# A change to a kernel

A Trainium2 kernel in raw Bass. Each change is traced through the code before it is run; then its result is given, and at the end why.

## The inputs

From the reference program:

~~~python
D_MODEL = 1024
BATCH = 1
SEQ = 1024
DEPTH = 1
EPS = 1e-6
POOL_WINDOWS = (2, 4, 8, 16)
POOL_GROUP = D_MODEL // 8
POOL_WIDTH = len(POOL_WINDOWS) * POOL_GROUP
DIL_PAIRS = ((128, 1), (512, 4), (2048, 16))
DIL_HEADS_PER_GROUP = 4
DIL_HEADS = len(DIL_PAIRS) * DIL_HEADS_PER_GROUP
DIL_HEAD_DIM = 64
DIL_QKV_WIDTH = DIL_HEADS * DIL_HEAD_DIM
DIL_OUT_WIDTH = DIL_HEADS_PER_GROUP * DIL_HEAD_DIM
REL_BUCKETS = 32
REL_MAX_DIST = 2048
SB_HEADS = 4
SB_HEAD_DIM = 128
SB_WIDTH = SB_HEADS * SB_HEAD_DIM
SB_BLOCK = 128
S5_WIDTH = D_MODEL // 2
S5_CH = 16
S5_GROUPS = S5_WIDTH // S5_CH
S5_STATE = 64
FFN_HIDDEN = ((8 * D_MODEL + 3 * 256 - 1) // (3 * 256)) * 256
N_BRANCHES = 4
IN_WIDTH = POOL_WIDTH + 3 * DIL_QKV_WIDTH + 3 * SB_WIDTH + S5_WIDTH
BRANCH_WIDTHS = (POOL_WIDTH, DIL_OUT_WIDTH, SB_WIDTH, S5_WIDTH)
BRANCH_WIDTH = sum(BRANCH_WIDTHS)
DN_HEAD_DIM = 128
DN_WIDTH = D_MODEL // 2
DN_HEADS = DN_WIDTH // DN_HEAD_DIM
SHORT_CONV = 4
GLA_VAL_DIM = 128
def setup_inputs(seed=0):
    out = dict(first_inputs(seed))
    for name, value in second_inputs(seed + 1).items():
        if name != "x":
            out[name + "_2"] = value
    return out
def setup_inputs(seed=0):
    import zlib
    import numpy as np
    out = dict(_drawn_inputs(seed))
    spreads = {}
    factors = {'pool_scale': 3.018,
     's5_a_re': 200.0,
     's5_a_im': 62.72,
     's5_log_dt': 64.0,
     's5_b_re': 64.0,
     's5_b_im': 64.0,
     's5_c_re': 64.0,
     's5_c_im': 64.0,
     'ffn_norm_g': 2.955}
    for name, (base, spread) in spreads.items():
        noise = np.random.default_rng([zlib.crc32(name.encode()), seed]).standard_normal(out[name].shape)
        drawn = base * np.exp(spread * noise) if base else spread * noise
        out[name] = jnp.asarray(drawn.astype(out[name].dtype))
    for name, factor in factors.items():
        out[name] = (out[name] * factor).astype(out[name].dtype)
    return out
~~~

## The kernel

This version passes the check below. Parts that the changes do not touch are left out, as marked.

~~~python
import math
import numpy as np
import concourse.bass as bass
from concourse import mybir
from concourse.alu_op_type import AluOpType as ALU
F32 = mybir.dt.float32
F32R = mybir.dt.float32r
I32 = mybir.dt.int32
ACT = mybir.ActivationFunctionType
AXX = mybir.AxisListType.X
T = 1024
NEG = -1.0e30
# ... lines 13 to 33 left out
def shape_constants():
# ... lines 35 to 55 left out
    for g, d in enumerate(DILS):
# ... lines 57 to 59 left out
            pen[:, g, dist + 127] = 0.0
    c["hot"] = np.concatenate([hot.reshape(32, 1152), np.zeros((96, 1152), np.float32)])
    c["pen"] = pen.reshape(128, 1152)[0:4]
    blk = np.where(i[:, None] // 64 == i[None, :] // 64, 0.0, NEG).astype(np.float32)
# ... lines 64 to 69 stand in the diff
        for ft in fts:
# ... lines 71 to 77 stand in the diff
            if ft:
                plan.append((f"w_br{b}", ft - 1, 0, kt))
    tiles("w_in", range(34, 38), 8)
    tiles("w_gate", [24], 8)
    tiles("w_glu", [x for i in range(4) for x in (i, i + 4)], 4)
    merge(3, 4)
    tiles("w_in", range(0, 4), 8)
    merge(0, 4)
# ... lines 86 to 94 stand in the diff
    for n in FFN_CUT:
        tiles("w_up", [x for i in range(k0, k0 + n) for x in (i, i + 22)], 8)
        tiles("w_down", range(8), n, k0)
        k0 += n
    tiles("w_in2", [28], 8)
    for hp in range(2):
        for h in (2 * hp, 2 * hp + 1):
            tiles("w_in2", [h, 4 + h, 8 + h, 12 + h], 8)
    for hp in range(2):
        tiles("w_in2", [16 + hp, 18 + hp], 8)
        tiles("w_in2", [20 + 2 * hp, 21 + 2 * hp, 24 + 2 * hp, 25 + 2 * hp], 8)
    tiles("w_o", range(8), 8)
# ... lines 107 to 114 left out
TB = 4 * T
# ... lines 116 to 154 left out
class Signals:
# ... lines 156 to 168 left out
    def give(self, kind, *which):
        return self.count(kind, which, 1)
    def land(self, kind, *which):
        return self.count(kind, which, 16)
# ... lines 173 to 175 left out
    def then_inc(self, *a):
        return self
    def activation(self, *a, **k):
        return self
# ... lines 180 to 183 left out
    def dma_start(self, *a, **k):
        return self
# ... lines 186 to 209 left out
class Engine:
    def __init__(self, e, signals, own):
        self.e, self.signals, self.own, self.n, self.past, self.products = e, signals, own, 0, {}, 0
    def wait_ge(self, kind, *which):
        if (kind, which) == (self.own, (0,)):
            return
        name, value = self.signals.at(kind, which)
        if value > self.past.get(name, 0):
            self.e.wait_ge(self.signals.sems[name], value)
            self.past[name] = value
# ... lines 220 to 225 left out
    def next_product(self, name, ft, k0=0):
# ... lines 227 to 241 left out
    def of(self, name):
        return self.aps[self.place[name]]
def build(nc, A, out, scr, spill, bsc):
    from contextlib import ExitStack
    ctx = ExitStack()
    with ctx:
        sig = Signals(lambda kind: ctx.enter_context(nc.semaphore(kind)))
        give, land = sig.give, sig.land
        named = [0]
        def mem(name, addr, shape, dt=F32):
            named[0] += 1
            h = nc.alloc_sbuf_tensor_at(f"{name}_{named[0]}", list(shape), dt, offset=addr)
            return h[tuple(slice(None) for _ in shape)]
        def tile(name, addr, dt=F32):
            return mem(name, addr, [128, T], dt)
# ... lines 257 to 259 left out
        psum = Pairs(pairs)
# ... lines 261 to 274 left out
        XH = [mem("xhi", base0, [128, 8, T], F32R), mem("xlo", base0 + 8 * TB, [128, 8, T], F32R)]
        heap = base0 + 16 * TB
        y_at = heap + 8 * TB
        work_at = heap + 16 * TB
        Y = [mem("yhi", y_at, [128, 4, T], F32R), mem("ylo", y_at + 4 * TB, [128, 4, T], F32R)]
        merged = mem("merged", heap, [128, 8, T])
# ... lines 281 to 285 left out
        def load_weights(sp, i):
# ... lines 287 to 289 left out
            sp.e.dma_start(raws[i % RING][:, 0:kt, :], A[name][ft, :, k0:k0 + kt, :]).then_inc(*land(f"w_raw{i % RING}", i))
        def weights_hi(act, i):
            kt = PLAN[i][3]
            act.wait_ge(f"w_raw{i % RING}", i)
            if i >= RING:
                act.wait_ge("prod", i - RING)
# ... lines 296 to 301 left out
        def begin_sp(sp, name, ft, k0=0):
            i = sp.next_product(name, ft, k0)
            if 1 <= i and i + 5 < len(PLAN):
                load_weights(sp, i + 5)
            return i
        def begin_act(act, name, ft, k0=0):
            i = act.next_product(name, ft, k0)
            if 1 <= i and i + 2 < len(PLAN):
                weights_hi(act, i + 2)
            return i
        def begin_dve(dve, name, ft, k0=0):
            i = dve.next_product(name, ft, k0)
            if 1 <= i and i + 2 < len(PLAN):
                weights_lo(dve, i + 2)
            return i
        dense = [0, 1, 2]
        def product_steps(pe, ring, name, ft, xs, *until, k0=0, order=None):
            i = pe.next_product(name, ft, k0)
            s, kt = i % RING, PLAN[i][3]
            assert kt == len(xs)
            ps = psum.take(pe, ring, i, *until)
            pe.wait_ge("w_lo", i)
            ins = None
            for at, k in enumerate(order or range(kt)):
                hi, lo, ready = xs[k]
                pe.wait_ge(*ready)
                for n, (w, x) in enumerate(((whis, hi), (whis, lo), (wlos, hi))):
                    for h in range(2):
                        ins = pe.e.matmul(ps[:, h * 512:(h + 1) * 512], w[s][:, k, :], x[:, h * 512:(h + 1) * 512],
                                          start=(at == 0 and n == 0), stop=(at == kt - 1 and n == 2))
                if at == kt - 1:
                    ins.then_inc(*give("prod", i))
                yield
        def product(*args, **kw):
            for _ in product_steps(*args, **kw):
                pass
# ... lines 338 to 357 left out
        def drive(gens):
            gens = list(gens)
            while gens:
                for g in list(gens):
                    try:
                        next(g)
                    except StopIteration:
                        gens.remove(g)
# ... lines 366 to 369 left out
        def input_sp(sp):
            sp.e.dma_start(V, A["vecs"]).then_inc(*land("c_vecs"))
            sp.e.dma_start(ident, A["c_ident"]).then_inc(*land("c_ident"))
            sp.e.dma_start(BC.rearrange("p a b c -> p a (b c)"), A["s5bc"]).then_inc(*land("c_s5bc"))
            sp.e.dma_start(cpos, A["c_tpos"][:, 0:128]).then_inc(*land("c_pos"))
            for k in range(8):
                sp.e.dma_start(X[:, k, :], A["xT"][:, k, :]).then_inc(*land(f"lane{k}", "x"))
# ... lines 377 to 416 left out
        XN = [(XH[0][:, k, :], XH[1][:, k, :], ("xn_lo", k)) for k in range(8)]
# ... lines 418 to 560 left out
        def s5_sp(sp):
            begin_sp(sp, "w_in", 34)
            begin_sp(sp, "w_in", 35)
            sp.e.dma_start(hot, A["c_hot"]).then_inc(*land("c_hot"))
            sp.e.dma_start(pen, A["c_pen"]).then_inc(*land("c_pen"))
            sp.e.dma_start(relb, A["rel_bias"]).then_inc(*land("c_relb"))
            sp.wait_ge("bias_row", 2)
            sp.e.dma_start(bsc, brow).then_inc(*land("bsc"))
            sp.wait_ge("s5_ks", 1, 1)
            sp.wait_ge("s5_mzero")
            for q in range(8):
                sp.e.dma_start(Mk[16 * q:16 * q + 16, :, 16 * q:128], Ks[:, :, 0:128 - 16 * q]).then_inc(*land("s5_mk", q))
# ... lines 573 to 582 left out
        def s5_pe(pe):
            ring = [0, 1]
# ... lines 585 to 655 left out
        def s5_act(act):
            def u_tile(f):
                i = begin_act(act, "w_in", 34 + f)
                act.wait_ge("prod", i)
# ... lines 660 to 668 left out
            for hf in range(2):
# ... lines 670 to 681 left out
                else:
                    i = begin_act(act, "w_gate", 24)
                    act.wait_ge("prod", i)
                    act.e.activation(g_early, psum.of(i), ACT.Sigmoid).then_inc(*give("gate", 3, 0))
# ... lines 686 to 701 left out
            for f in range(4):
                begin_act(act, "w_glu", f)
                i = begin_act(act, "w_glu", f + 4)
                act.wait_ge("prod", i)
                if f >= 2:
                    act.wait_ge("glu", f - 2)
                act.e.activation(sgl[f % 2], psum.of(i), ACT.Sigmoid).then_inc(*give("glu_sig", f))
            for f in range(4):
                act.wait_ge("glu", f)
                hi_of(act, Y[0][:, f, :], U[:, f, :], "ys5_hi", f)
        def s5_dve(dve):
# ... lines 713 to 812 left out
            for f in range(4):
                i = begin_dve(dve, "w_glu", f)
                dve.wait_ge("prod", i)
# ... lines 816 to 820 left out
                dve.e.tensor_tensor(U[:, f, :], U[:, f, :], sgl[f % 2], ALU.mult).then_inc(*give("glu", f))
# ... lines 822 to 826 left out
        COND = {0: cond_tiles(work_at), 2: cond_tiles(work_at), 4: cond_tiles(work_at + 2 * TB)}
        def cond_sp(sp, j0):
            adr, _ = COND[j0]
            def load(i):
                j, k = j0 + i // 8, i % 8
                if i >= 3:
                    sp.wait_ge("ada", j0, i - 3)
                sp.e.dma_start(adr[i % 3], A["w_ada"][k, :, j * T:(j + 1) * T]).then_inc(*land(f"adr{i % 3}", j0, i))
            load(0)
            load(1)
            for i in range(16):
                yield
                if i + 2 < 16:
                    load(i + 2)
                if i % 8 == 7:
                    yield
                    yield
# ... lines 844 to 866 left out
        def cond_pe(pe, j0):
            _, ada = COND[j0]
# ... lines 869 to 879 left out
        SG = {3: [sgl[0], sgl[1]], 0: None, 1: None, 2: None}
        BEFORE = {0: 3, 1: 0, 2: 1}
        KT = {3: 4, 0: 4, 1: 2, 2: 4}
        def gate_buffer(b, ft):
            if b == 3:
                return g_early if ft == 0 else SG[3][(ft - 1) % 2]
# ... lines 886 to 892 stand in the diff
                if ft < 7:
                    gate(ft + 1)
                if ft == 0 and branch:
                    branch(pe)
                next(beside, None)
                product(pe, dense, f"w_br{b}", ft, ys, ("merged", 3, ft) if b == 3 else ("br", b, ft))
                next(beside, None)
                next(beside, None)
            for _ in beside:
# ... lines 902 to 907 stand in the diff
                    act.wait_ge("merged", b, ft - 2)
                else:
                    act.wait_ge(*clear)
                act.e.activation(gate_buffer(b, ft), psum.of(i), ACT.Sigmoid).then_inc(*give("gate", b, ft))
            if b != 3:
                gate(0)
            for ft in range(8):
                if ft < 7:
                    gate(ft + 1)
                if ft == 0 and branch:
                    branch(act)
                begin_act(act, f"w_br{b}", ft)
                if done:
# ... lines 921 to 927 stand in the diff
                if ft < 7:
                    gate(ft + 1)
                if ft == 0 and branch:
                    branch(dve)
                next(beside, None)
# ... lines 933 to 939 stand in the diff
                    dve.e.tensor_tensor(g, psum.of(i), g, ALU.mult).then_inc(*give("br", b, ft))
                    dve.wait_ge("br", b, ft)
                    dve.wait_ge("merged", BEFORE[b], ft)
                    dve.e.tensor_tensor(merged[:, ft, :], merged[:, ft, :], g, ALU.add).then_inc(*give("merged", b, ft))
                next(beside, None)
                next(beside, None)
                if done:
# ... lines 947 to 958 stand in the diff
                begin_sp(sp, f"w_br{b}", ft)
                next(beside, None)
# ... lines 961 to 966 stand in the diff
        psets = [[mem("pool", work_at + 2304 + (3 * a + b) * 4160, [128, PADW + T]) for b in range(3)] for a in range(2)]
        pool_top = work_at + 2304 + 6 * 4160
        SG[0] = [tile("sg", pool_top + n * TB) for n in range(2)]
        YPOOL = [(Y[0][:, f, :], Y[1][:, f, :], ("yp_lo", f)) for f in range(4)]
        def window_tiles(g):
            u, s, s2 = psets[g % 2]
            src, dst = u, s
            for _ in range(g + 1):
                src, dst = dst, (s2 if dst is s else s)
            return u, s, s2, src, dst
        def pool_sp(sp):
            sp.wait_ge("merged", 3, 7)
            sp.wait_ge("mod", 1)
            sp.e.dma_start(cnt, A["c_cnt"]).then_inc(*land("c_cnt"))
            sp.e.dma_start(pw, A["pool_w"]).then_inc(*land("c_pw"))
# ... lines 982 to 997 left out
        def pool_act(act):
            act.wait_ge("merged", 3, 7)
            act.wait_ge("mod", 1)
            for g in range(4):
                i = begin_act(act, "w_in", g)
                act.wait_ge("prod", i)
# ... lines 1004 to 1014 left out
        def pool_dve(dve):
            dve.wait_ge("merged", 3, 7)
# ... lines 1017 to 1020 left out
            for g in range(4):
                w = 2 << g
                begin_dve(dve, "w_in", g)
                u, s, s2, _, _ = window_tiles(g)
# ... lines 1025 to 1029 left out
                while step < w:
                    if step > 1:
                        dve.wait_ge(*dve.last)
                    dve.e.tensor_tensor(dst[:, PADW:], src[:, PADW:], src[:, PADW - step:PADW + T - step], ALU.add).then_inc(*dve.step())
# ... lines 1034 to 1047 left out
        def pool_rest_sp(sp):
            sp.wait_ge("yp_lo", 3)
        blkm = mem("blk", y_at, [128, 128])
        dbias = mem("dbias", y_at + 512, [128, 4, 256])
# ... lines 1052 to 1057 stand in the diff
        dstat = [mem("dstat", y_at + 66048 + 64 * n, [128, 8]) for n in range(3)]
        dO = [mem("dO", y_at + 66240 + 1088 * n, [128, 264]) for n in range(4)]
        def dil_width(g, blk):
            full = (g == 0 and blk > 0) or (g == 1 and blk % 2 == 1)
# ... lines 1062 to 1073 left out
        def dil_sp(sp):
            sp.wait_ge("merged", 0, 7)
            sp.wait_ge("mod", 3)
            sp.e.dma_start(blkm, A["c_blk"]).then_inc(*land("c_blk"))
            def queries(g):
                for ft in (4 + 2 * g, 5 + 2 * g):
                    begin_sp(sp, "w_in", ft)
                    for _ in range(8):
                        yield
            for g in range(3):
# ... lines 1084 to 1086 left out
                for n, h in enumerate(HN_):
                    src = bass.AP(tensor=bsc.tensor, offset=bsc.offset + (h * 3 + g) * 384, ap=[[1, 128], [1, 256]])
                    sp.e.dma_start(dbias[:, n, :], src).then_inc(*land(f"dbias{n}", g))
                if g == 0:
# ... lines 1091 to 1097 stand in the diff
                        next(side, None)
                    if i >= 3:
                        u = 8 * g + i - 3
                        sp.wait_ge("dil_oc", u)
                        sp.wait_ge("dil_e", u, 3)
                        for x, (to, of) in enumerate(dil_stores(g, i - 3)):
                            sp.e.dma_start(to, of).then_inc(*land(f"dil_st{u % 4}{x}", u))
                for _ in side:
                    pass
        def dil_pe(pe):
            side_ring, s_ring, t_ring, o_ring = [0], [3], [1], [2]
            def queries(ring, g):
                for n, ft in enumerate((4 + 2 * g, 5 + 2 * g)):
                    yield from product_steps(pe, ring, "w_in", ft, XN, ("dil_q", g, n))
# ... lines 1112 to 1134 left out
            def outs(g, blk):
# ... lines 1136 to 1141 left out
                for n, h in enumerate(HN_):
# ... lines 1143 to 1145 left out
                ins.then_inc(*give("dil_o", u))
            for g in range(3):
                if g == 0:
                    drive([queries(dense, 0)])
                for n in range(2):
                    product(pe, dense, "w_in", 10 + 2 * g + n, XN, ("dil_k", g, n))
                for n in range(2):
                    product(pe, dense, "w_in", 16 + 2 * g + n, XN, ("dil_v", g, n))
# ... lines 1154 to 1160 stand in the diff
                        next(side, None)
                    if i < 8:
                        scores(g, i)
# ... lines 1164 to 1167 left out
                for _ in side:
                    pass
        def dil_act(act):
            def queries(g):
                for n, ft in enumerate((4 + 2 * g, 5 + 2 * g)):
                    i = begin_act(act, "w_in", ft)
                    for _ in range(7):
                        yield
                    act.wait_ge("prod", i)
                    if g == 2:
                        act.wait_ge("dil_o", 7)
                    act.e.copy(Qs[g % 2][:, n, :].rearrange("p (r l) -> p l r", r=DILS[g]),
                               psum.of(i).rearrange("p (l r) -> p l r", r=DILS[g])).then_inc(*give("dil_q", g, n))
                    yield
# ... lines 1182 to 1191 left out
            def values(g, blk):
# ... lines 1193 to 1196 left out
                if u >= 2:
                    act.wait_ge("dil_o", u - 2)
                act.e.copy(dP[u % 2][:, :, 0:nk, :], tv[:, :, 0:nk, :]).then_inc(*give("dil_p", u))
            act.wait_ge("merged", 0, 7)
            act.wait_ge("mod", 3)
            for g in range(3):
                if g == 0:
                    drive([queries(0)])
                for n in range(4):
                    i = begin_act(act, "w_in", (10, 11, 16, 17)[n] + 2 * g)
                    act.wait_ge("prod", i)
                    if g:
# ... lines 1209 to 1215 stand in the diff
                        next(side, None)
                    if i < 8:
                        scores(g, i)
                    if 0 <= i - 2 < 8:
# ... lines 1220 to 1225 stand in the diff
                    begin_dve(dve, "w_in", ft)
                    for _ in range(8):
                        yield
# ... lines 1229 to 1253 left out
            def outs(g, blk):
                u = 8 * g + blk
                dve.wait_ge("dil_o", u)
                dve.e.tensor_copy(dO[u % 4][:, 0:256], psum.of(f"dilo{u}")[:, 0:256]).then_inc(*give("dil_oc", u))
            dve.wait_ge("ada_mm", 3)
            for g in range(3):
                if g == 0:
                    drive([queries(0)])
                for ft in (10 + 2 * g, 11 + 2 * g):
                    begin_dve(dve, "w_in", ft)
                for n in range(2):
                    begin_dve(dve, "w_in", 16 + 2 * g + n)
                    dve.wait_ge("dil_vT", g, n)
# ... lines 1267 to 1273 stand in the diff
                        next(side, None)
                    if i < 8:
                        scores(g, i)
                    if 0 <= i - 3 < 8:
                        outs(g, i - 3)
                for _ in side:
                    pass
        dR = mem("dR", work_at + 2 * TB, [128, 3, 8, 264])
        dM = mem("dM", work_at + 2 * TB + 25344, [128, 8, 4])
        dE = mem("dE", work_at + 2 * TB + 25472, [128, 3, 8, 4])
        dD = mem("dD", work_at + 2 * TB + 25856, [128, 8, 4])
        dD2 = mem("dD2", work_at + 2 * TB + 25984, [128, 8, 4])
        dyc = tile("dyc", work_at + 2 * TB + 26112)
        SG[1] = [tile("sg", work_at + n * TB) for n in range(2)]
        sb_first = [tile("sbfirst", y_at + n * TB) for n in (3, 7, 2)]
        YDIL = [(Y[0][:, f, :], Y[1][:, f, :], ("yd_lo", f)) for f in range(2)]
        def combine_sp(sp):
            for u in range(20, 24):
                dil_stored(sp, u)
            sp.wait_ge("dil_o", 23)
            for g in range(3):
                sp.e.dma_start(dR[:, g, :, :], scr[g].rearrange("(a p) c -> p a c", p=128)).then_inc(*land(f"dR{g}"))
# ... lines 1296 to 1307 left out
        def combine_act(act):
# ... lines 1309 to 1311 left out
            for n, ft in enumerate((22, 26, 30)):
                i = begin_act(act, "w_in", ft)
                act.wait_ge("prod", i)
# ... lines 1315 to 1318 left out
        def combine_dve(dve):
# ... lines 1320 to 1347 left out
            for ft in (22, 26, 30):
                begin_dve(dve, "w_in", ft)
            for f in range(2):
                dve.wait_ge("yd_t", f)
                if f:
                    dve.wait_ge("yd_lo", 0)
# ... lines 1354 to 1364 stand in the diff
        sbwk = [(mem("sbt1", x, [128, 512]), mem("sbt2", y, [128, 512]), mem("sbhi", x, [128, 512], F32R), mem("sblo", y, [128, 512], F32R))
                for x, y in wk_at]
        sbacc = mem("sbacc", work_at + 38912, [128, 512])
        YSB = [(Y[0][:, h, :], Y[1][:, h, :], ("ysb_lo", h, 1)) for h in range(4)]
# ... lines 1369 to 1379 left out
        def sb_sp(sp):
            sp.wait_ge("merged", 1, 7)
            sp.wait_ge("mod", 5)
            sp.e.dma_start(negU, A["c_negU"]).then_inc(*land("c_negU"))
# ... lines 1384 to 1389 stand in the diff
                kb, cs = u["kb"], u["cs"]
                qT, kT = sb_qk[u["h"] % 2]
                z = bank.take(pe, zring, f"sbz{u['n']}", ("sb_w" if u["first"] else "sb_z", u["n"]))
# ... lines 1393 to 1398 left out
            def weights(u):
                cs, n = u["cs"], u["n"]
                _, _, hi, lo = sbwk[n % 5]
# ... lines 1402 to 1407 left out
                if u["kb"] > 0:
                    c = bank.take(pe, col, f"sbc{n}", ("sb_acc", n, 1))
                    pe.e.matmul(c[:, cs], rO, hi[:, cs], start=True, stop=False)
                    pe.e.matmul(c[:, cs], rO, lo[:, cs], start=False, stop=True).then_inc(*give("sb_e", n, 1))
# ... lines 1412 to 1419 left out
            def qkv(h):
                yield from product_steps(pe, ring, "w_in", 22 + h, XN, ("sb_q", h))
                yield from product_steps(pe, ring, "w_in", 26 + h, XN, ("sb_k", h))
                yield from product_steps(pe, ring, "w_in", 30 + h, XN, ("sb_v", h))
            for p in range(2, 8):
                bank.read_by[p] = [x for x in psum.read_by.get(p // 2, ())]
            for h in range(4):
# ... lines 1427 to 1433 stand in the diff
                    if i > 0:
                        next(side, None)
                        next(side, None)
# ... lines 1437 to 1442 left out
                for _ in side:
# ... lines 1444 to 1446 left out
        def sb_act(act):
# ... lines 1448 to 1458 left out
            def parts(u):
                cs, n = u["cs"], u["n"]
                _, t2, hi, _ = sbwk[n % 5]
# ... lines 1462 to 1478 left out
            def qkv(h):
                for name, ft, fn in (("sb_q", 22, None), ("sb_k", 26, None), ("sb_v", 30, None)):
                    i = begin_act(act, "w_in", ft + h)
                    for _ in range(7):
                        yield
                    if name == "sb_q":
                        act.wait_ge("prod", i)
                        if h >= 2:
                            act.wait_ge("sb_o", 12 * (h - 1) - 1)
                        act.e.mul(sb_qk[h % 2][0], psum.of(i), 128.0 ** -0.5).then_inc(*give("sb_q", h))
                    if name == "sb_v":
                        act.wait_ge("prod", i)
                        act.wait_ge("sb_vt", h - 1)
                        act.e.copy(sbv, psum.of(i)).then_inc(*give("sb_v", h))
                    yield
            act.wait_ge("merged", 1, 7)
            act.wait_ge("mod", 5)
            act.wait_ge("c_negU")
            act.e.copy(rU, negU).then_inc(*give("sb_ones", 0))
            act.wait_ge("sb_mo")
# ... lines 1499 to 1505 stand in the diff
                    if i > 0:
                        next(side, None)
                        next(side, None)
# ... lines 1509 to 1534 left out
        def sb_dve(dve):
# ... lines 1536 to 1540 left out
            def parts(u):
                cs, n = u["cs"], u["n"]
                _, t2, hi, lo = sbwk[n % 5]
# ... lines 1544 to 1563 left out
            def values(u):
                if u["kb"] == 0:
# ... lines 1566 to 1568 left out
                    lo_of(dve, Y[1][:, h, qs], bank.of(f"sbo{h}{qc}"), Y[0][:, h, qs], "ysb_lo", h, qc)
            def qkv(h):
                for name, ft in (("sb_q", 22), ("sb_k", 26), ("sb_v", 30)):
                    i = begin_dve(dve, "w_in", ft + h)
                    for _ in range(7):
                        yield
                    if name == "sb_k":
                        dve.wait_ge("prod", i)
                        if h >= 2:
# ... lines 1578 to 1590 stand in the diff
                    if i > 0:
                        next(side, None)
                        next(side, None)
                    if i < n:
# ... lines 1595 to 1597 left out
                    if 0 <= i - 2 < n:
                        weights(units[i - 2])
                    if 0 <= i - 3 < n:
                        values(units[i - 3])
                for _ in side:
                    pass
        SG[2] = [tile("sg", work_at + n * TB) for n in range(2)]
# ... lines 1605 to 1615 stand in the diff
        X2 = merged
        xls = [tile("xl", base0 + (8 * n + 7) * TB) for n in range(2)]
        sq_acc = tile("sqacc", work_at)
        sq_tmp = tile("sqtmp", work_at + TB)
        HN = [(XH[0][:, k, :], XH[1][:, k, :], ("hn_lo", k)) for k in range(8)]
        def out_sp(sp):
            for ft in range(8):
                sp.wait_ge("prod", OUT0 - 1)
                if ft >= 2:
                    sp.wait_ge("x2", ft - 2)
                sp.e.dma_start(xls[ft % 2], A["xT"][:, ft, :]).then_inc(*land(f"lane{ft % 2}", "x", ft))
# ... lines 1627 to 1630 left out
        def out_act(act):
            for k in range(4, 8):
                act.wait_ge("merged", 2, k)
                act.wait_ge("prod", OUT0 - 1)
# ... lines 1635 to 1642 left out
        def out_dve(dve):
# ... lines 1644 to 1650 left out
            for ft in range(8):
                i = begin_dve(dve, "w_out", ft)
                dve.wait_ge("prod", i)
# ... lines 1654 to 1670 left out
        FH, FSG, _, FUV = ffn_tiles(y_at + TB, False)
# ... lines 1672 to 1696 left out
        def ffn1_act(act):
            for c, k0, n in PARTS:
                for i in range(k0, k0 + n):
# ... lines 1700 to 1709 left out
                    if c:
                        act.wait_ge("prod", DOWN_END[c - 1])
# ... lines 1712 to 1725 left out
        def ffn1_dve(dve, before_root):
            for c, k0, n in PARTS:
                for i in range(k0, k0 + n):
# ... lines 1729 to 1735 left out
                    dve.wait_ge("prod", j)
# ... lines 1737 to 1740 left out
                    dve.wait_ge("prod", j)
# ... lines 1742 to 1747 left out
                for ft in range(8):
                    j = begin_dve(dve, "w_down", ft, k0)
                    dve.wait_ge("prod", j)
# ... lines 1751 to 1777 left out
        def ffn2_act(act):
            for c, k0, n in PARTS:
                for i in range(k0, k0 + n):
                    for v in range(2):
                        j = begin_act(act, "w_up2", 22 * v + i)
                        act.wait_ge("prod", j)
# ... lines 1784 to 1789 left out
                    if c:
                        act.wait_ge("prod", DOWN2_END[c - 1])
# ... lines 1792 to 1794 left out
        def ffn2_dve(dve):
            for v in range(2):
                dve.e.memset(GSG[v][:, 0:FPAD], 0.0).then_inc(*give("f2_zero", v))
            for c, k0, n in PARTS:
                for i in range(k0, k0 + n):
                    u = GUV[i % 2]
                    for v in range(2):
# ... lines 1802 to 1809 left out
                        dve.e.scalar_tensor_tensor(dst, raw[:, 1:T + 1], w[1], dst, ALU.mult, ALU.add).then_inc(*dve.step())
                        dve.wait_ge(*dve.last)
                        dve.e.scalar_tensor_tensor(dst, raw[:, 0:T], w[0], dst, ALU.mult, ALU.add).then_inc(*give("f2_conv", v, i))
# ... lines 1813 to 1819 left out
                for ft in range(8):
                    j = begin_dve(dve, "w_down2", ft, k0)
                    dve.wait_ge("prod", j)
# ... lines 1823 to 1834 left out
        COMB = [[comb[:, 32 * n + 8 * j:32 * n + 8 * j + 8] for j in range(4)] for n in range(2)]
# ... lines 1836 to 1889 left out
        def mean_dve(dve, ln, mu):
            dve.wait_ge(f"{ln}_s")
            dve.e.tensor_scalar(mu, psum.of(f"{ln}_s"), 1.0 / T, None, ALU.mult).then_inc(*give(f"{ln}_mu"))
# ... lines 1893 to 1964 left out
        def proj_sp(sp):
            begin_sp(sp, "w_in2", 28)
            sp.wait_ge("ln0_lo", 7)
            for name, dst in (("upper", upper), ("mS", mS), ("mT", mT), ("lev", lev), ("mG", mG)):
                sp.e.dma_start(dst, A["c_" + name]).then_inc(*land("c_" + name))
            sp.e.dma_start(g2, A["gate2"]).then_inc(*land("c_g2"))
            puts = iter(range(8))
            def project(ft):
                begin_sp(sp, "w_in2", ft)
                for _ in range(4):
                    k = next(puts, None)
                    if k is not None:
                        sp.wait_ge("put", k)
                        sp.e.dma_start(spill[:, k, :], X2[:, k, :]).then_inc(*land(f"lane{k}", "spill"))
            def away(ft):
                project(ft)
                sp.wait_ge("z_out", ft)
                sp.e.dma_start(spill[:, 8 + SLOT[ft], :], work_tile("z", ft)).then_inc(*land(f"away{SLOT[ft]}", 0))
# ... lines 1983 to 1994 left out
        def proj_pe(pe):
# ... lines 1996 to 2002 left out
            def gates():
# ... lines 2004 to 2042 left out
        def proj_act(act):
            later = []
            puts = iter(range(8))
            def put():
                _, _, ga, ba = COMB[0]
# ... lines 2048 to 2058 left out
            def gates():
                act.wait_ge("abt", 1)
                act.e.activation(beta, abt[:, :, 4:8], ACT.Sigmoid).then_inc(*give("beta"))
# ... lines 2062 to 2078 left out
            def conv(ft):
                i = begin_act(act, "w_in2", ft)
                work_free(act, "raw", ft)
                act.wait_ge("prod", i)
# ... lines 2083 to 2095 left out
            def away(ft):
                i = begin_act(act, "w_in2", ft)
                work_free(act, "z", ft)
                act.wait_ge("prod", i)
# ... lines 2100 to 2105 left out
            act.wait_ge("prod", i)
# ... lines 2107 to 2115 left out
            for hp in range(2):
                for ft in (16 + hp, 18 + hp):
# ... lines 2118 to 2121 left out
                    act.wait_ge("prod", i)
                    for k in range(8):
                        act.wait_ge(f"lane{k}", "spill")
                    act.e.mul(gq0 if ft == 16 else gk0, psum.of(i), 0.125 if ft == 16 else 1.0).then_inc(*give("gqk", ft))
                    projected()
                for ft in (20 + 2 * hp, 21 + 2 * hp):
                    i = begin_act(act, "w_in2", ft)
                    work_free(act, "v", ft)
                    act.wait_ge("prod", i)
# ... lines 2131 to 2134 left out
        def proj_dve(dve):
# ... lines 2136 to 2141 left out
            def gates():
# ... lines 2143 to 2181 left out
            def token(ft):
                dve.wait_ge("tok", ft)
                if ft < 16:
                    if ft == 8:
                        for k in range(8):
                            dve.wait_ge(f"lane{k}", "spill")
# ... lines 2188 to 2301 left out
        def prep_dve(dve, b, wb, before):
            Mm, Tm, Yy, Ml = wb
            Zb, ATb = Z[:, b, :], AT[:, b, :]
            if before is None:
                dve.wait_ge("prod", O0 - 1)
# ... lines 2307 to 2367 left out
        def delta_pe(pe):
            for p in range(4):
                bank.read_by[2 * p] = bank.read_by[2 * p + 1] = psum.read_by.get(p, ())
            ring = list(range(8))
            for r in range(2):
                drive([prep_pe(pe, ring, b, WB[n]) for n, b in enumerate(ROUNDS[r])])
            ring, o_ring = [0, 1, 2, 3], [4, 5, 6, 7]
# ... lines 2375 to 2524 left out
        def gla_sp(sp):
            sp.wait_ge("rc_o", 7, 3)
            sp.e.dma_start(scanm, A["c_scanm"]).then_inc(*land("c_scanm"))
            for h in range(4):
                sp.wait_ge(f"away{h}", 0)
                sp.e.dma_start(zD[h], spill[:, 8 + h, :]).then_inc(*land(f"away{h}", "back"))
            for x, (dst, s) in enumerate(((GQ[1], 8), (GK[1], 9))):
                sp.wait_ge(f"away{s}", 0)
                sp.e.dma_start(dst, spill[:, 8 + s, :]).then_inc(*land(f"away{s}", "back"))
            for hp in range(2):
                for hh in range(2):
# ... lines 2536 to 2538 left out
                    sp.e.dma_start(NORM[f][1], spill[:, 8 + f, :]).then_inc(*land(f"away{f}", "back"))
# ... lines 2540 to 2667 left out
        def o_sp(sp):
# ... lines 2669 to 2671 left out
            for k in range(8):
                sp.e.dma_start(X1[:, k, :], spill[:, k, :]).then_inc(*land(f"lane{k}", "back"))
# ... lines 2674 to 2685 left out
        def o_dve(dve):
# ... lines 2687 to 2689 left out
            for ft in range(8):
                i = begin_dve(dve, "w_o", ft)
                dve.wait_ge("prod", i)
# ... lines 2693 to 2702 left out
        def ln1_act(act):
# ... lines 2704 to 2708 left out
            _, _, ga, ba = COMB[1]
# ... lines 2710 to 2737 left out
        def ln2_sp(sp):
            for k in range(8):
                sp.wait_ge("xo", k)
                sp.e.dma_start(out[:, k, :], X1[:, k, :]).then_inc(*land(f"lane{k}", "out"))
            for k in range(8):
                sp.wait_ge(f"lane{k}", "out")
        def tensor(pe):
# ... lines 2745 to 2758 left out
            drive([gla_pe(pe, 0), gla_pe(pe, 1), norms(pe, norm_pe)])
# ... lines 2760 to 2763 left out
        def scalar(act):
            input_act(act)
            s5_act(act)
            merge_act(act, 3, ("glu", 3))
            pool_act(act)
            merge_act(act, 0, ("merged", 3, 7), branch=lambda e: pool_mix_act(e, 3))
# ... lines 2770 to 2776 stand in the diff
            proj_act(act)
            delta_act(act)
            act.e.preload_act_table_set("natural_log_exp_and_others")
            drive([gla_act(act, 0), gla_act(act, 1), norms(act, norm_act)])
# ... lines 2781 to 2784 left out
        def vector(dve):
            input_dve(dve)
            s5_dve(dve)
            merge_dve(dve, 3, beside=cond_dve(dve, 0))
            pool_dve(dve)
            merge_dve(dve, 0, branch=lambda e: pool_mix_dve(e, 3), beside=cond_dve(dve, 2))
# ... lines 2791 to 2797 stand in the diff
            ln0_dve(dve)
            proj_dve(dve)
            delta_dve(dve)
            drive([gla_dve(dve, 0), gla_dve(dve, 1), norms(dve, norm_dve)])
# ... lines 2802 to 2805 left out
        def gpsimd(pool):
            s5_pool(pool)
            sb_pool(pool)
# ... lines 2809 to 2821 stand in the diff
            gla_sp(sp)
            o_sp(sp)
            ffn2_sp(sp)
# ... lines 2825 to 2829 left out
        psum.read_by, psum.place = {}, {}
        bank.read_by, bank.place = {}, {}
        dense[:] = [0, 1, 2]
# ... lines 2833 to 2885 left out
def kernel(**inputs):
    import concourse.bacc as bacc
    from concourse.bass_utils import run_bass_kernel_spmd
    arrays = layouts(inputs)
    nc = bacc.Bacc("TRN2", target_bir_lowering=False, num_devices=1)
# ... lines 2891 to 2897 stand in the diff
    o = r.results[0]["out_0"]
    return np.ascontiguousarray(o.transpose(1, 0, 2).reshape(1024, T).T).reshape(1, T, 1024)
~~~

## The check

Each version is built for the chip and then run in the instruction-level simulator with its race detector on. The run must end, and the outputs must be finite and agree with the reference within bounds. A version can fail by a data race, a semaphore race, a deadlock, NaN or inf, wrong values, a read of memory that it has not written, or a refusal by the build. The simulator fills memory that was never written with NaN and refuses most reads of bytes that still belong to an earlier tile. The race detector takes semaphore waits and drains, with what follows from them, as order. Queue order serves between TensorE's matmuls and transposes, except in the row-tile case below; on another engine it does not order a compute instruction's write after an earlier compute instruction's read, whatever the distance. It also counts as data races, when nothing orders them, two engines on one PSUM bank and 32-partition quadrant, reads included; two matmuls from different row tiles of one tiling mode into one bank and quadrant; and two Pool instructions in which different Q7 cores both read or both write the same 16 partitions, the cores being counted from each operand's start partition. A wait on an engine's compute instruction covers its earlier compute instructions. Most reads of SBUF or PSUM bytes last written under another tensor's name are refused, padding included.

## Change 1, to the kernel above

~~~diff
--- before.py
+++ after.py
@@ -64,6 +64,10 @@
     c["blk"] = blk
     return {k: np.ascontiguousarray(v) for k, v in c.items()}
 CONST_SHAPES = {k: v.shape for k, v in shape_constants().items()}
+EARLY_DIL = ((1, 2), (1, 4))
+EARLY_SB = ((2, 2), (2, 4), (2, 0))
+RESIDENT = ((2, 0),)
+EARLY = EARLY_DIL + EARLY_SB
 def weight_plan():
     plan = []
     def tiles(name, fts, kt, k0=0):
@@ -71,7 +75,7 @@
             plan.append((name, ft, k0, kt))
     def merge(b, kt, beside=()):
         for ft in range(9):
-            if ft < 8 and (b, ft) != (3, 0):
+            if ft < 8 and (b, ft) != (3, 0) and (b, ft) not in EARLY:
                 plan.append(("w_gate", b * 8 + ft, 0, 8))
             if ft == 1:
                 plan.extend(("w_in", x, 0, 8) for x in beside)
@@ -86,9 +90,11 @@
     tiles("w_in", [4, 5], 8)
     for g in range(3):
         tiles("w_in", [10 + 2 * g, 11 + 2 * g, 16 + 2 * g, 17 + 2 * g] + ([6 + 2 * g, 7 + 2 * g] if g < 2 else []), 8)
+    tiles("w_gate", [8 * b + ft for b, ft in EARLY_DIL], 8)
     merge(1, 2, (22, 26, 30))
     for h in range(1, 4):
         tiles("w_in", [22 + h, 26 + h, 30 + h], 8)
+    tiles("w_gate", [8 * b + ft for b, ft in EARLY_SB], 8)
     merge(2, 4)
     tiles("w_out", range(8), 8)
     k0 = 0
@@ -886,7 +892,8 @@
             return SG[b][ft % 2]
         def merge_pe(pe, b, ys, branch=None, beside=iter(())):
             def gate(ft):
-                product(pe, dense, "w_gate", b * 8 + ft, XN, ("gate", b, ft))
+                if (b, ft) not in EARLY:
+                    product(pe, dense, "w_gate", b * 8 + ft, XN, ("gate", b, ft))
             if b != 3:
                 gate(0)
             for ft in range(8):
@@ -902,6 +909,8 @@
                 pass
         def merge_act(act, b, clear, branch=None, done=None):
             def gate(ft):
+                if (b, ft) in EARLY:
+                    return
                 i = begin_act(act, "w_gate", b * 8 + ft)
                 act.wait_ge("prod", i)
                 if ft - 2 >= (1 if b == 3 else 0):
@@ -921,7 +930,8 @@
                     done(act, ft)
         def merge_dve(dve, b, branch=None, beside=iter(()), done=None):
             def gate(ft):
-                begin_dve(dve, "w_gate", b * 8 + ft)
+                if (b, ft) not in EARLY:
+                    begin_dve(dve, "w_gate", b * 8 + ft)
             if b != 3:
                 gate(0)
             for ft in range(8):
@@ -933,7 +943,7 @@
                 i = begin_dve(dve, f"w_br{b}", ft)
                 g = gate_buffer(b, ft)
                 dve.wait_ge("prod", i)
-                dve.wait_ge("gate", b, ft)
+                dve.wait_ge("gate_in" if (b, ft) in EARLY and (b, ft) not in RESIDENT else "gate", b, ft)
                 if b == 3:
                     dve.e.tensor_tensor(merged[:, ft, :], psum.of(i), g, ALU.mult).then_inc(*give("merged", b, ft))
                 else:
@@ -947,12 +957,22 @@
                     done(dve, ft)
             for _ in beside:
                 pass
-        def merge_sp(sp, b, branch=None, beside=iter(())):
+        def merge_sp(sp, b, clear, branch=None, beside=iter(())):
+            def gate(ft):
+                if (b, ft) not in EARLY:
+                    begin_sp(sp, "w_gate", b * 8 + ft)
+                elif (b, ft) not in RESIDENT:
+                    if ft - 2 >= (1 if b == 3 else 0):
+                        sp.wait_ge("merged", b, ft - 2)
+                    else:
+                        sp.wait_ge(*clear)
+                    sp.wait_ge("gate_out", b, ft)
+                    sp.e.dma_start(gate_buffer(b, ft), spill[:, 18 + 8 * b + ft, :]).then_inc(*land("gate_in", b, ft))
             if b != 3:
-                begin_sp(sp, "w_gate", b * 8)
+                gate(0)
             for ft in range(8):
                 if ft < 7:
-                    begin_sp(sp, "w_gate", b * 8 + ft + 1)
+                    gate(ft + 1)
                 if ft == 0 and branch:
                     branch(sp)
                 next(beside, None)
@@ -961,6 +981,31 @@
                 next(beside, None)
             for _ in beside:
                 pass
+        def early_pe(pe, ring, gates):
+            for b, ft in gates:
+                yield from product_steps(pe, ring, "w_gate", 8 * b + ft, XN, ("gate", b, ft))
+        def early_act(act, gates, into, clear):
+            for n, (b, ft) in enumerate(gates):
+                i = begin_act(act, "w_gate", 8 * b + ft)
+                for _ in range(7):
+                    yield
+                act.wait_ge("prod", i)
+                act.wait_ge("gate_out", *gates[n - 1]) if n else act.wait_ge(*clear)
+                act.e.activation(into, psum.of(i), ACT.Sigmoid).then_inc(*give("gate", b, ft))
+                yield
+        def early_dve(dve, gates):
+            for b, ft in gates:
+                begin_dve(dve, "w_gate", 8 * b + ft)
+                for _ in range(8):
+                    yield
+        def early_sp(sp, gates, into):
+            for b, ft in gates:
+                begin_sp(sp, "w_gate", 8 * b + ft)
+                for _ in range(8):
+                    yield
+                if (b, ft) not in RESIDENT:
+                    sp.wait_ge("gate", b, ft)
+                    sp.e.dma_start(spill[:, 18 + 8 * b + ft, :], into).then_inc(*land("gate_out", b, ft))
         PADW = 16
         cnt = mem("cnt", work_at, [128, 64])
         pw = mem("pw", work_at + 256, [128, 4, 128])
@@ -1052,6 +1097,7 @@
         Qs = [mem("Qs", y_at + 4608 + n * 8192, [128, 2, T]) for n in range(2)]
         K2 = mem("K2", y_at + 20992, [128, 2, T])
         Vf = mem("Vf", y_at + 29184, [128, 2, T])
+        dil_gate = tile("dgate", y_at + 29184)
         Vt = mem("Vt", y_at + 37376, [128, 8, 256])
         dS = [mem("dS", y_at + 45568 + n * TB, [128, 4, 256]) for n in range(3)]
         dP = [mem("dP", y_at + 57856 + n * TB, [128, 4, 2, 128]) for n in range(2)]
@@ -1091,7 +1137,7 @@
                     drive([queries(0)])
                 for ft in (10 + 2 * g, 11 + 2 * g, 16 + 2 * g, 17 + 2 * g):
                     begin_sp(sp, "w_in", ft)
-                side = queries(g + 1) if g < 2 else iter(())
+                side = queries(g + 1) if g < 2 else early_sp(sp, EARLY_DIL, dil_gate)
                 for i in range(11):
                     if i > 1:
                         next(side, None)
@@ -1154,7 +1200,7 @@
                     ps = psum.take(pe, dense, f"dilv{g}{n}", ("dil_vt", g, n))
                     pe.wait_ge("dil_v", g, n)
                     transposed(pe, ps, Vf[:, n, :], 8, "dil_vT", g, n)
-                side = queries(side_ring, g + 1) if g < 2 else iter(())
+                side = queries(side_ring, g + 1) if g < 2 else early_pe(pe, side_ring, EARLY_DIL)
                 for i in range(11):
                     if i > 1:
                         next(side, None)
@@ -1209,7 +1255,7 @@
                         act.wait_ge("dil_o", 8 * g - 1)
                     o = (K2 if n < 2 else Vf)[:, n % 2, :].rearrange("p (r l) -> p l r", r=DILS[g])
                     act.e.copy(o, psum.of(i).rearrange("p (l r) -> p l r", r=DILS[g])).then_inc(*give("dil_k" if n < 2 else "dil_v", g, n % 2))
-                side = queries(g + 1) if g < 2 else iter(())
+                side = queries(g + 1) if g < 2 else early_act(act, EARLY_DIL, dil_gate, ("dil_vT", 2, 1))
                 for i in range(11):
                     if i > 1:
                         next(side, None)
@@ -1220,6 +1266,7 @@
                         values(g, i - 2)
                 for _ in side:
                     pass
+            act.wait_ge("gate_out", *EARLY_DIL[-1])
         def dil_dve(dve):
             def queries(g):
                 for ft in (4 + 2 * g, 5 + 2 * g):
@@ -1267,7 +1314,7 @@
                     if g:
                         dve.wait_ge("dil_o", 8 * g - 1)
                     dve.e.tensor_copy(Vt[:, :, 128 * n:128 * n + 128], psum.of(f"dilv{g}{n}").rearrange("p (b f) -> p b f", b=8)).then_inc(*give("dil_vt", g, n))
-                side = queries(g + 1) if g < 2 else iter(())
+                side = queries(g + 1) if g < 2 else early_dve(dve, EARLY_DIL)
                 for i in range(11):
                     if i > 1:
                         next(side, None)
@@ -1354,11 +1401,11 @@
                 dve.e.tensor_copy(dyc, psum.of(f"yd{f}")).then_inc(*give("yd_c", f))
                 dve.wait_ge("yd_hi", f)
                 lo_of(dve, Y[1][:, f, :], dyc, Y[0][:, f, :], "yd_lo", f)
-        negU = mem("negU", work_at, [128, 128])
-        negO = mem("negO", work_at + 512, [128, 128])
-        rU = mem("rU", work_at + 1024, [128, 128], F32R)
-        rO = mem("rO", work_at + 1536, [128, 128], F32R)
-        sbv = tile("sbv", work_at + 2048)
+        sbv = tile("sbv", work_at)
+        negU = mem("negU", work_at + TB, [128, 128])
+        negO = mem("negO", work_at + TB + 512, [128, 128])
+        rU = mem("rU", work_at + TB + 1024, [128, 128], F32R)
+        rO = mem("rO", work_at + TB + 1536, [128, 128], F32R)
         sb_qk = [sb_first[0:2], [tile("sbqk", work_at + 6144 + n * TB) for n in range(2)]]
         sbVt = mem("sbVt", work_at + 14336, [128, 8, 128])
         wk_at = [(work_at + 18432 + 4096 * n, work_at + 18432 + 4096 * n + 2048) for n in range(5)]
@@ -1384,6 +1431,7 @@
             for h in range(1, 4):
                 for ft in (22 + h, 26 + h, 30 + h):
                     begin_sp(sp, "w_in", ft)
+            drive([early_sp(sp, EARLY_SB, sbv)])
         def sb_pe(pe):
             ring, zring, col, oring = [0], [2, 3, 4], [5], [6, 7]
             def scores(u):
@@ -1427,7 +1475,7 @@
                 ps = psum.take(pe, ring, f"sbvt{h}", ("sb_vt", h))
                 pe.wait_ge("sb_v", h) if h else pe.wait_ge("sb_q0", 2)
                 transposed(pe, ps, sbv if h else sb_first[2], 8, "sb_vT", h)
-                side = qkv(h + 1) if h < 3 else iter(())
+                side = qkv(h + 1) if h < 3 else early_pe(pe, ring, EARLY_SB)
                 units = SBU[h]
                 n = len(units)
                 for i in range(n + 3):
@@ -1499,7 +1547,7 @@
             act.e.copy(rO, negO).then_inc(*give("sb_ones", 1))
             act.e.preload_act_table_set("natural_log_exp_and_others")
             for h in range(4):
-                side = qkv(h + 1) if h < 3 else iter(())
+                side = qkv(h + 1) if h < 3 else early_act(act, EARLY_SB, sbv, ("sb_vT", 3))
                 units = SBU[h]
                 n = len(units)
                 for i in range(n + 3):
@@ -1578,13 +1626,14 @@
                             dve.wait_ge("sb_o", 12 * (h - 1) - 1)
                         dve.e.tensor_copy(sb_qk[h % 2][1], psum.of(i)).then_inc(*give("sb_k", h))
                     yield
+            dve.wait_ge("merged", 1, 7)
             dve.e.memset(negO, -1.0).then_inc(*give("sb_mo"))
             for h in range(4):
                 dve.wait_ge("sb_vT", h)
                 if h:
                     dve.wait_ge("sb_o", 12 * h - 1)
                 dve.e.tensor_copy(sbVt.rearrange("p a b -> p (a b)"), psum.of(f"sbvt{h}")).then_inc(*give("sb_vt", h))
-                side = qkv(h + 1) if h < 3 else iter(())
+                side = qkv(h + 1) if h < 3 else early_dve(dve, EARLY_SB)
                 units = SBU[h]
                 n = len(units)
                 for i in range(n + 3):
@@ -1601,15 +1650,15 @@
                         values(units[i - 3])
                 for _ in side:
                     pass
-        SG[2] = [tile("sg", work_at + n * TB) for n in range(2)]
+        SG[2] = [sbv, tile("sg", work_at + TB)]
         WX = [mem("wxhi", work_at + 2 * TB, [128, 4, T], F32R), mem("wxlo", work_at + 6 * TB, [128, 4, T], F32R)]
         OUT0 = PLAN.index(("w_out", 0, 0, 8))
         MX = [((WX, Y)[k // 4][0][:, k % 4, :], (WX, Y)[k // 4][1][:, k % 4, :], ("mx_lo", k)) for k in range(8)]
-        def early_act(act, ft):
+        def merged_hi(act, ft):
             if ft < 4:
                 act.wait_ge("merged", 2, ft)
                 hi_of(act, MX[ft][0], merged[:, ft, :], "mx_hi", ft)
-        def early_dve(dve, ft):
+        def merged_lo(dve, ft):
             if ft < 4:
                 dve.wait_ge("mx_hi", ft)
                 lo_of(dve, MX[ft][1], merged[:, ft, :], MX[ft][0], "mx_lo", ft)
@@ -2770,7 +2819,7 @@
             dil_act(act)
             merge_act(act, 1, ("dil_o", 23), branch=combine_act)
             sb_act(act)
-            merge_act(act, 2, ("ysb_lo", 3, 1), done=early_act)
+            merge_act(act, 2, ("ysb_lo", 3, 1), done=merged_hi)
             out_act(act)
             ffn1_act(act)
             ln0_act(act)
@@ -2791,7 +2840,7 @@
             dil_dve(dve)
             merge_dve(dve, 1, branch=combine_dve, beside=cond_dve(dve, 4))
             sb_dve(dve)
-            merge_dve(dve, 2, done=early_dve)
+            merge_dve(dve, 2, done=merged_lo)
             last_square = out_dve(dve)
             ffn1_dve(dve, last_square)
             comb_dve(dve)
@@ -2809,13 +2858,13 @@
         def sync(sp):
             input_sp(sp)
             s5_sp(sp)
-            merge_sp(sp, 3, beside=cond_sp(sp, 0))
+            merge_sp(sp, 3, ("glu", 3), beside=cond_sp(sp, 0))
             pool_sp(sp)
-            merge_sp(sp, 0, branch=pool_rest_sp, beside=cond_sp(sp, 2))
+            merge_sp(sp, 0, ("merged", 3, 7), branch=pool_rest_sp, beside=cond_sp(sp, 2))
             dil_sp(sp)
-            merge_sp(sp, 1, branch=combine_sp, beside=cond_sp(sp, 4))
+            merge_sp(sp, 1, ("dil_o", 23), branch=combine_sp, beside=cond_sp(sp, 4))
             sb_sp(sp)
-            merge_sp(sp, 2)
+            merge_sp(sp, 2, ("ysb_lo", 3, 1))
             out_sp(sp)
             ffn1_sp(sp)
             proj_sp(sp)
@@ -2891,7 +2940,7 @@
     A = {k: nc.dram_tensor("in_" + k, v.shape, F32, kind="ExternalInput").ap() for k, v in arrays.items()}
     out = nc.dram_tensor("out_0", (128, 8, T), F32, kind="ExternalOutput").ap()
     scr = nc.dram_tensor("scr", (3, T, 264), F32, kind="Internal").ap()
-    spill = nc.dram_tensor("spill", (128, 18, T), F32, kind="Internal").ap()
+    spill = nc.dram_tensor("spill", (128, 50, T), F32, kind="Internal").ap()
     bsc = nc.dram_tensor("bsc", (4, 3, 384), F32, kind="Internal").ap()
     build(nc, A, out, scr, spill, bsc)
     r = run_bass_kernel_spmd(nc, [{"in_" + k: v for k, v in arrays.items()}], core_ids=[0])
~~~

### Trace

1. The hunks, in order.
- Constants: early gates (1,2), (1,4), (2,2), (2,4), (2,0); (2,0) is resident.
- `weight_plan`: these leave `merge`; `w_gate` 10, 12 follow the dilated loop, 18, 20, 16 follow the SB heads.
- `merge_pe`, `merge_act`, `merge_dve`: skip early gates; DVE waits on `gate_in` for reloaded ones.
- `merge_sp`: gains `clear`; reloads from `spill[:, 18 + 8*b + ft]` into `gate_buffer`, landing `gate_in`.
- New `early_pe/act/dve/sp`; signals `gate`, `gate_out`.
- `dil_gate`: a new tile name at `y_at + 29184`, the address of `Vf`.
- Dilated `side` for g = 2 runs the early generators; ACT ends with a `gate_out` (1,4) wait.
- SB: `sbv` moves to `work_at`; `negU`, `negO`, `rU`, `rO` move to `work_at + TB`.
- SB `side` for h = 3; a DVE wait before the `negO` memset.
- `SG[2] = [sbv, sg at work_at + TB]`; renames to `merged_hi/lo`; callers; `spill` grows to 50 rows.

2. Plan order. The plan now reads ... 20, 21 (`w_in`), gates 10, 12, gate 8, gate 9, `w_in` 22, 26, 30, `w_br1` 0, `w_br1` 1, gate 11, `w_br1` 2, `w_br1` 3, gate 13. In `merge_pe` b = 1: gate(0), gate(1), branch, br0, gate(2) skipped, br1, gate(3), br2, gate(4) skipped, br3, gate(5). The sequences agree. For b = 2 the plan gives 18, 20, 16, then gate 17, `w_br2` 0; all four engines skip (2,0), (2,2), (2,4) in `merge_*`. They match.

3. Spill rows. 18+8+2 = 28, 30, 36, 38, all below 50; old users take rows 0 to 17. The write lands `gate_out`, and the reload is preceded by `sp.wait_ge("gate_out", b, ft)`. DRAM order is closed there.

4. Shared DMA semaphores. The Trainium skill, page "DMA: Bandwidth & Descriptors", warns that two DMAs in flight on one semaphore can fill each other's count. Can two `gate_out` DMAs overlap? The store of (1,4) waits on `gate` (1,4), and that activation waits on `gate_out` (1,2). Store (2,2) is issued after SP has itself waited on `gate_out` (1,4) in `merge_sp`. For `gate_in`: reload (1,4) waits on `merged` (1,2), which follows DVE's wait on `gate_in` (1,2). Reload (2,2) follows `sp.wait_ge("merged", 1, 7)`. One DMA per semaphore at a time.

5. `dil_gate` over `Vf`. It covers bytes 29184 to 33280, which is `Vf[:, 0, :]`. The first activation waits on `("dil_vT", 2, 1)`, the last transposition of g = 2, which covers the n = 0 reads on PE. The store reads `dil_gate`, written under that name. No printed line reads `Vf` after the transposes. Later overwriters: `work_at = y_at + 32768`, so `dil_gate` ends at `work_at + 512` and overlaps `SG[1][0]`; below that it overlaps `Y[1][:, 3]` and `sb_first[1]` (`y_at + 28672`). ACT writes gate (1,0) into `SG[1][0]`, and the `sb_first` copies sit in `combine_act`; both come after `act.wait_ge("gate_out", *EARLY_DIL[-1])`. `dR` starts at `work_at + 8192`, clear of it.

6. Deadlock in the dilated side loop. `next(side)` runs at i = 2..10; the printed lines show one call per trip, and the generators hold 16 yields, so the rest drains in `for _ in side`. With one call per trip: PE finishes product 10 on its 8th step (i = 9), ACT waits on `prod` on its 8th step (i = 9). PE step 9 (i = 10) takes ring [0] again and needs `gate` (1,2), issued by ACT at i = 9. SP step 9 waits on `gate` (1,2) and stores. ACT's second activation waits on that store, which needs nothing later from ACT. `load_weights` for product 12 precedes PE's need by five products. `w_lo` for product 12 is issued two products earlier. No cycle is visible, and two calls per trip only compress the same order.

7. PSUM. `early_pe` takes ring [0] with the reader `("gate", b, ft)`, given by the only reader, the sigmoid. In SB, ring [0] is pair 0, banks 0 and 1; `bank` rings use 2 to 7. Pair 0 was last read under `("sb_vt", 3)`, recorded by `psum.take`. The body of `take` is left out; the recorded signal is the right one.

8. SB layout. `sbv` 0 to 4096, `negU` 4096, `negO` 4608, `rU` 5120, `rO` 5632 to 6144, `sbqk` from 6144. No overlap. All four small tiles now lie on `SG[1][1]`. Its last users are DVE's merge ops, ending in `merged` (1,7). SP waits on it before `negU`, ACT before `rU`, `rO`, and DVE's new wait guards the memset. `Engine.wait_ge` skips `(own, (0,))` and values not above `self.past`; DVE's earlier waits on `merged` end at (0,7), so the wait is issued. `sbv` lies on `SG[1][0]`, last read for `merged` (1,6), covered by ACT's wait.

9. Early SB gates into `sbv`. First write (2,2) waits on `("sb_vT", 3)`, PE's last read of `sbv`. Write (2,4) waits on `gate_out` (2,2); write (2,0) waits on `gate_out` (2,4). No wait on `gate_out` (2,0), which is never given. SP reaches these stores after its `begin_sp` calls for h = 1..3, whose loads depend only on earlier products. DVE reads `gate_buffer(2, 0)` = `SG[2][0]` = `sbv` after `gate` (2,0), same name as the writer.

10. Merge b = 2 buffer reuse. ft = 2 reload into `sbv` waits on `merged` (2,0), the last read of the previous content. ft = 4 waits on `merged` (2,2). ACT's gate (2,6) waits on `merged` (2,4), which follows `gate_in` (2,4). Gate (2,1) writes over `negU`..`rO` and `sbqk[0]` (4096 to 8192) after `("ysb_lo", 3, 1)`, the last head's output, which follows PE's score and weight matmuls.

11. SP position in merges. At ft = 1 SP blocks on `merged` (b,0), before `begin_sp` of br1 and before the `next(beside)` of that trip. Does `merged` (1,0) need later SP work? DVE runs `next(beside)` once before br0 at ft = 0; SP's same call issued load 0, 1 earlier at ft = 0, and its three calls there issue loads up to 3. At ft = 3 SP waits on `merged` (1,2); by then it has made nine calls, DVE seven before that merge, PE seven before br2. `cond_dve` and `cond_pe` bodies are left out. By call count SP stays ahead. Weights for br0 and br2 were loaded five products earlier.

12. Activation tables. Sigmoid now interleaves with exp and ln work on ACT, after `preload_act_table_set`. The Trainium skill, page "ScalarE: Activation LUTs", states that a compiler pass places a table load before each activation that needs one, so the cost is time. Operands are PSUM fp32 in, SBUF fp32 out, legal for ScalarE.

13. Weighing. Order, rows, semaphores and overlaps each close on a printed wait. The riskiest new access is the `dil_gate` store racing later writers of `y_at + 29184` to `work_at + 512`, closed by `act.wait_ge("gate_out", *EARLY_DIL[-1])`. Remaining doubt lies in unprinted SB and cond bodies. The version is expected to pass.

Verdict before the run: it passes the check (chance of passing: 70 in 100).

### Result

The version passed the check. It also gave the right result on a Trainium2 chip.

## Why change 1 passed

A near version read memory that it had not written, or went out of bounds:

~~~text
RuntimeError: Attempt to read data for sbuf tensor sg_158_206 (id: 163) accessed memory that's potentially conflicting with
  - sbv_129_177 (line 259, 
~~~

From that version to this one:

~~~diff
--- before.py
+++ after.py
@@ -1651,5 +1651,5 @@
                 for _ in side:
                     pass
-        SG[2] = [tile("sg", work_at + n * TB) for n in range(2)]
+        SG[2] = [sbv, tile("sg", work_at + TB)]
         WX = [mem("wxhi", work_at + 2 * TB, [128, 4, T], F32R), mem("wxlo", work_at + 6 * TB, [128, 4, T], F32R)]
         OUT0 = PLAN.index(("w_out", 0, 0, 8))
~~~

The weakest place is the resident gate (2,0), which never goes through `spill`. In `sb_act`, `early_act(act, EARLY_SB, sbv, ("sb_vT", 3))` writes its sigmoid into `sbv`, and `merge_sp` skips the reload through `elif (b, ft) not in RESIDENT`. The first reader is `merge_dve` at b = 2, ft = 0: `dve.e.tensor_tensor(g, psum.of(i), g, ALU.mult)` with `g = SG[2][0]`. The line `SG[2] = [sbv, tile("sg", work_at + TB)]` makes reader and writer one tensor.

The near version kept `tile("sg", work_at + n * TB)`: the same 4096 bytes at `work_at` under a new name. The rule comes from the check's statement: most reads of SBUF or PSUM bytes last written under another tensor's name are refused. The message names `sg_158_206` as read and `sbv_129_177` as the conflict; it prints no instruction, so the reader is likely that multiply. Before the change the `sg` line was safe because `gate(0)` in `merge_act` wrote `gate_buffer(2, 0)` under that name first; `if (b, ft) in EARLY: return` removes that write.

Ordering is equal in both versions, through the wait on `"gate"` (2,0), so the near version would likely read the right bytes on a chip (not run). The passing version's chip run gave the right result.

The trace in hindsight. Step 9 decided it: `SG[2][0]` is `sbv`, "same name as the writer", the very line the near version lacks. Step 13 ranked the `dil_gate` store as the riskiest access and did not single out this read. Step 6 miscounts: the listing and the diff together print two `next(side, None)` calls per trip, so i = 2..10 make 18 calls, PE finishes product 10 at i = 5 rather than i = 9, and the 16 yields are used up inside the loop. Its conclusion, no cycle, held.

Steps 7, 10, 11 and 12 rested on left-out lines: the body of `psum.take`, the SB `weights` and `values` bodies behind `("ysb_lo", 3, 1)`, the `cond_dve` and `cond_pe` bodies, and table loads around `preload_act_table_set`. The run ended without deadlock or reported race and with right values, which settles those doubts for the check.

To carry over. When a change leaves a result resident in a buffer for a later stage and drops that stage's own write, check that the later stage reads through the tensor handle that wrote it; most reads of it through a fresh allocation at the same address are refused by the check even when the waits are right.
